# A change to a kernel

A Trainium2 kernel in raw Bass. Each change is traced through the code before it is run; then its result is given, and at the end why.

## The inputs

From the reference program:

~~~python
D_MODEL = 1024
BATCH = 1
SEQ = 512
DEPTH = 2
DEC_BATCH = 8
DEC_SEQ = 8
PAST_LEN = 4096
PAGE_SIZE = 128
N_MIXERS = 2
N_A_LAYERS = (DEPTH + 1) // 2
N_B_LAYERS = DEPTH // 2
HEAD_SIZE = 64
RWKV_HEADS = D_MODEL // HEAD_SIZE
DECAY_LORA = 64
AAA_LORA = 64
GATE_LORA = 128
GN_EPS = 6.4e-4
CONV_WIDTH = 31
LN_EPS = 1e-5
N_KEYS = 128
N_EXPERTS = N_KEYS * N_KEYS
PEER_HEADS = 8
PEER_TOPK = 16
PEER_DQ = 256
PEER_DK_HALF = PEER_DQ // 2
PEER_BLOCK = 128
RMS_EPS = 1e-6
kernel_name = "rwkv7_conformerconv_peer_hybrid_step"
_drawn_inputs = setup_inputs
def setup_inputs(seed: int = 0) -> dict:
    key = jax.random.key(seed)
    ks = iter(jax.random.split(key, 64))
    f32 = jnp.float32
    nrm = lambda shape, scale: jax.random.normal(next(ks), shape, f32) * scale
    D, A, Bn = D_MODEL, N_A_LAYERS, N_B_LAYERS
    H, N = RWKV_HEADS, HEAD_SIZE
    return {
        "x_prompt": nrm((BATCH, SEQ, D), 1.0),
        "x_sample": nrm((DEC_BATCH, DEC_SEQ, D), 1.0),
        "state_wkv": nrm((A, DEC_BATCH, H, N, N), 0.5),
        "state_shift": nrm((A, DEC_BATCH, D), 1.0),
        "state_conv": nrm((Bn, DEC_BATCH, CONV_WIDTH - 1, D), 0.5),
        "rwkv_mu": jax.random.uniform(next(ks), (A, 6, D), f32),
        "rwkv_w_rkv": nrm((A, 3, D, D), D ** -0.5),
        "rwkv_w0": nrm((A, D), 0.5) - 1.0,
        "rwkv_w1": nrm((A, D, DECAY_LORA), D ** -0.5),
        "rwkv_w2": nrm((A, DECAY_LORA, D), 0.5 * DECAY_LORA ** -0.5),
        "rwkv_a0": nrm((A, D), 0.1),
        "rwkv_a1": nrm((A, D, AAA_LORA), D ** -0.5),
        "rwkv_a2": nrm((A, AAA_LORA, D), 0.5 * AAA_LORA ** -0.5),
        "rwkv_g1": nrm((A, D, GATE_LORA), D ** -0.5),
        "rwkv_g2": nrm((A, GATE_LORA, D), GATE_LORA ** -0.5),
        "rwkv_k_k": 0.85 + nrm((A, D), 0.05),
        "rwkv_k_a": 1.0 + nrm((A, D), 0.05),
        "rwkv_r_k": nrm((A, H, N), 0.1),
        "rwkv_ln_w": 1.0 + nrm((A, D), 0.05),
        "rwkv_ln_b": nrm((A, D), 0.01),
        "rwkv_w_o": nrm((A, D, D), D ** -0.5),
        "conv_w_pw1": nrm((Bn, D, 2 * D), D ** -0.5),
        "conv_b_pw1": nrm((Bn, 2 * D), 0.01),
        "conv_w_dw": nrm((Bn, CONV_WIDTH, D), CONV_WIDTH ** -0.5),
        "conv_b_dw": nrm((Bn, D), 0.01),
        "conv_ln_g": 1.0 + nrm((Bn, D), 0.05),
        "conv_ln_b": nrm((Bn, D), 0.01),
        "conv_w_pw2": nrm((Bn, D, D), D ** -0.5),
        "conv_b_pw2": nrm((Bn, D), 0.01),
        "norm_mix": 1.0 + nrm((DEPTH, D), 0.05),
        "norm_ffn": 1.0 + nrm((DEPTH, D), 0.05),
        "peer_w_q": nrm((DEPTH, D, PEER_HEADS * PEER_DQ), D ** -0.5),
        "peer_sub_keys": nrm((DEPTH, PEER_HEADS, 2, N_KEYS, PEER_DK_HALF), PEER_DK_HALF ** -0.5),
        "peer_u": nrm((DEPTH, N_EXPERTS, D), D ** -0.5),
        "peer_v": nrm((DEPTH, N_EXPERTS, D), PEER_HEADS ** -0.5),
        "norm_final": 1.0 + nrm((D,), 0.05),
    }
def setup_inputs(seed=0):
    import zlib
    import numpy as np
    out = dict(_drawn_inputs(seed))
    spreads = {}
    factors = {'rwkv_ln_b': 2.774,
     'conv_b_pw1': 4.516,
     'conv_b_dw': 3.308,
     'conv_ln_b': 4.989,
     'conv_b_pw2': 3.636}
    for name, (base, spread) in spreads.items():
        noise = np.random.default_rng([zlib.crc32(name.encode()), seed]).standard_normal(out[name].shape)
        drawn = base * np.exp(spread * noise) if base else spread * noise
        out[name] = __import__('jax').numpy.asarray(drawn.astype(out[name].dtype))
    for name, factor in factors.items():
        out[name] = (out[name] * factor).astype(out[name].dtype)
    return out
~~~

## The kernel

This version passes the check below. Parts that the changes do not touch are left out, as marked.

~~~python
import concourse.bass as bass
from concourse import mybir
from contextlib import ExitStack
import numpy as np
F32 = mybir.dt.float32
U32 = mybir.dt.uint32
ALU = mybir.AluOpType
ACT = mybir.ActivationFunctionType
AX = mybir.AxisListType
P = 128
D = 1024
C = D // P
T = 512
SB, ST = 8, 8
NS = SB * ST
N = T + NS
HALF = N // 2
NB = T // P
HD = 64
TAPS = 31
PAST = TAPS - 1
HEADS, TOPK, NKEYS = 8, 16, 128
# ... lines 23 to 29 left out
 NMIX0, NMIX1, NFFN0, NFFN1, NFIN, TAP0) = (0, 6, 7, 8, 9, 10, 11, 12, 13, 14, 15, 16, 17, 18,
                                            19, 20, 21, 22, 23, 24)
NPAR = TAP0 + TAPS
class Steps:
    def __init__(self, sem, names, start=0, a_pass_ahead=False):
        self.sem, self.names, self.next = sem, list(names), 0
        self.start = len(self.names) if a_pass_ahead else start
    def value(self, name, i=0):
        return i * len(self.names) + (self.start + self.names.index(name) + 1)
# ... lines 39 to 46 left out
    def at(self, name):
        assert self.names[self.next] == name, (name, self.names[self.next])
        self.next = (self.next + 1) % len(self.names)
        return self.sem
class Region:
    def __init__(self, tensor, at=0):
        self.tensor, self.at = tensor, at
# ... lines 54 to 71 left out
def rmsnorm(nc, K, gain, out, store=None, ahead=()):
    n = K.name()
    act_s = Steps(K.sem(f"{n}_act"), [f"square{c}" for c in range(C)] + ["root"])
# ... lines 75 to 78 left out
    root, inv = K.small[:, 2 * N:3 * N], K.small[:, 3 * N:4 * N]
    with nc.Block() as block:
        @block.scalar
        def _(act):
# ... lines 83 to 87 left out
            act.activation(halves(root), of_banks(K.ps, 0), ACT.Sqrt,
                                      bias=K.eps[:, 0:1], scale=1.0 / D).then_inc(act_s.at("root"), 1)
# ... lines 90 to 99 left out
            dve.wait_ge(act_s.sem, act_s.value("root"))
# ... lines 101 to 190 left out
def wkv(nc, K, I, xm, y_out, hid_wa, hid_g, R, wo_loaded, x_back):
# ... lines 192 to 196 left out
    at, rt, bt, kt = (factors[:, j, :] for j in range(4))
# ... lines 198 to 267 left out
    ps = K.ps
# ... lines 269 to 282 left out
    with nc.Block() as block:
        @block.sync
        def _(sp):
# ... lines 286 to 297 left out
            for j, m in enumerate(weight):
                sp.dma_start(K.w[j], I["w_rkv"][m]).then_inc(wl[j], 16)
            sp.wait_ge(zeroed, 1)
            load_state(0)
            for i in range(C):
                if i < C - 1:
                    for j, name in enumerate(("k1", "r1", "v1")):
                        sp.wait_ge(pe_s.sem, pe_s.value(f"{name}.{i}"))
                        sp.dma_start(K.w[j], I["w_rkv"][3 * (i + 1) + weight[j]]).then_inc(wl[j], 16)
                    sp.wait_ge(act_s.sem, act_s.value(f"k1.{i}"))
                    sp.wait_ge(dve_s.sem, dve_s.value(f"rk.{i}"))
                    sp.dma_start(prm, I["cpar"][i + 1]).then_inc(prm_loaded, 16)
                    sp.wait_ge(pe_s.sem, pe_s.value(f"g.{i}"))
                    sp.dma_start(low2, I["low2"][i + 1]).then_inc(low_loaded, 16)
                else:
                    for j, name in enumerate(("k1", "r1")):
                        sp.wait_ge(pe_s.sem, pe_s.value(f"{name}.{i}"))
                        sp.dma_start(K.w[j], I["w_o"][j]).then_inc(wo_loaded[j], 16)
# ... lines 316 to 320 left out
                for e in range(2):
                    q = of_head(e)
                    sp.dma_start(I["o_wkv_p"][i, q], state[q, q]).then_inc(p_stored, 16)
            sp.wait_ge(dve_s.sem, dve_s.value(f"y.{C - 1}"))
            sp.dma_start(K.x[:, X_EARLY:C, :], I["x"][:, X_EARLY:C, :]).then_inc(x_back, 16)
            store_s_state(C - 1)
            sp.dma_start(K.x[:, 0:X_EARLY, :], I["x"][:, 0:X_EARLY, :]).then_inc(x_back, 16)
# ... lines 328 to 587 left out
        def _(act):
            def decay_and_rate(n, h):
                act.wait_ge(pe_s.sem, pe_s.value(f"wa{h}.{n}"))
                act.activation(sg[:, of_half(h)], ps[:, 2, 0:HALF], ACT.Sigmoid, bias=prm[:, W0:W0 + 1]).then_inc(act_s.at(f"w{h}.{n}"), 1)
                act.activation(av[:, of_half(h)], ps[:, 3, 0:HALF], ACT.Sigmoid, bias=prm[:, A0:A0 + 1]).then_inc(act_s.at(f"a{h}.{n}"), 1)
            def key(n, h):
                act.wait_ge(pe_s.sem, pe_s.value(f"k{h}.{n}"))
                act.activation(k_s[:, of_half(h)], ps[:, 2 + h, 0:HALF], ACT.Copy)
                act.activation(sq[:, of_half(h)], ps[:, 2 + h, 0:HALF], ACT.Square, scale=prm[:, K_K:K_K + 1]).then_inc(act_s.at(f"k{h}.{n}"), 1)
# ... lines 597 to 599 left out
            def key_norm(n, h):
                act.wait_ge(pe_s.sem, pe_s.value(f"n{h}.{n}"))
                act.activation(nrm[:, of_half(h)], ps[:, 2 + h, 0:HALF], ACT.Sqrt).then_inc(act_s.at(f"n{h}.{n}"), 1)
            def value(n, h):
                act.wait_ge(pe_s.sem, pe_s.value(f"v{h}.{n}"))
                act.activation(v_s[:, of_half(h)], ps[:, 2 + h, 0:HALF], ACT.Copy).then_inc(act_s.at(f"v{h}.{n}"), 1)
            def exps(n, part):
# ... lines 607 to 611 left out
                if part == 2:
                    act.activation(e_prev, lprev, ACT.Exp, scale=-KAPPA)
                    act.activation(esc[:, n % 2], sc, ACT.Exp, scale=-KAPPA).then_inc(act_s.at(f"exps.{n}"), 1)
# ... lines 615 to 627 left out
            for i in range(C):
# ... lines 629 to 631 left out
                for e, bank in enumerate((6, 7)):
                    act.wait_ge(pe_s.sem, pe_s.value(f"gram_L{e}.{i}"))
                    act.activation(L[:, e], by_block(ps[:, bank, 0:NB * HD]), ACT.Copy)
                    act.activation(L_low[HD:P, e], by_block(ps[HD:P, bank, NB * HD:2 * NB * HD]), ACT.Copy).then_inc(act_s.at(f"gram_L{e}.{i}"), 1)
# ... lines 636 to 696 left out
                act.activation(ysq, yc, ACT.Square).then_inc(act_s.at(f"ysq.{i}"), 1)
                act.wait_ge(pe_s.sem, pe_s.value(f"var.{i}"))
                act.activation(halves(sd), of_banks(ps, 0), ACT.Sqrt, bias=K.eps[:, 1:2], scale=1.0 / HD).then_inc(act_s.at(f"sd.{i}"), 1)
        @block.vector
        def _(dve):
            tt, ts, stt = dve.tensor_tensor, dve.tensor_scalar, dve.scalar_tensor_tensor
            dve.memset(s_state, 0.0).then_inc(zeroed, 1)
            dve.memset(XT, 0.0)
            def logs(n):
# ... lines 706 to 719 left out
                tt(lprev, cum, sg, ALU.subtract).then_inc(dve_s.at(f"logs.{n}"), 1)
            def rated_key(n):
# ... lines 722 to 724 left out
                stt(out=kf, in0=kf, scalar=1.0, in1=k_s, op0=ALU.add, op1=ALU.mult).then_inc(dve_s.at(f"kf.{n}"), 1)
            def reciprocal(view, part):
                at = slice(part * N // 4, (part + 1) * N // 4)
                dve.reciprocal(view[:, at], view[:, at])
# ... lines 729 to 732 left out
            def unit_key(n):
                dve.drain()
                stt(out=kk, in0=k_s, scalar=prm[:, K_K:K_K + 1], in1=nrm, op0=ALU.mult, op1=ALU.mult).then_inc(dve_s.at(f"kk.{n}"), 1)
            def bonus_terms(n):
                dve.wait_ge(act_s.sem, act_s.value(f"r1.{n}"))
                stt(out=rk, in0=r_s, scalar=prm[:, R_K:R_K + 1], in1=kf, op0=ALU.mult, op1=ALU.mult).then_inc(dve_s.at(f"rk.{n}"), 1)
# ... lines 739 to 747 left out
            def new_sample_state(i):
# ... lines 749 to 751 left out
                tt(s_state, s_state, unsq(esc[:, i % 2, 3 * NB:3 * NB + SB], 2, P), ALU.mult).then_inc(dve_s.at(f"s_state.{i}"), 1)
# ... lines 753 to 781 left out
            for i in range(C):
# ... lines 783 to 786 left out
                tt(halves(bon[i % 2]), of_banks(ps, 2), halves(v_s), ALU.mult).then_inc(dve_s.at(f"bonus.{i}"), 1)
                for e in range(2):
                    dve.wait_ge(pe_s.sem, pe_s.value(f"gram_LT{e}.{i}"))
                    tt(XTd[:, e], by_block(ps[:, 4 + e, 0:NB * HD]), unsq(lev(0, 1), 1, NB), ALU.mult).then_inc(dve_s.at(f"maskLT{e}.{i}"), 1)
                dve.drain()
                for e in range(2):
                    tt(XTd[:, e], XTd[:, e], unsq(K.ident2, 1, NB), ALU.add).then_inc(dve_s.at(f"level0_{e}.{i}"), 1)
                banks = {("G", 0): 0, ("G", 1): 1, ("RB", 0): 2, ("RB", 1): 6, ("RK", 0): 3, ("RK", 1): 7}
                for name, dst, mask in (("G", G, K.m_before), ("RB", RB, K.m_upto), ("RK", RK, K.m_upto)):
                    for e in range(2):
                        dve.wait_ge(pe_s.sem, pe_s.value(f"gram_{name}{e}.{i}"))
                        tt(dst[:, e], by_block(ps[:, banks[name, e], :]), unsq(mask, 1, NB), ALU.mult).then_inc(dve_s.at(f"gram{name}{e}.{i}"), 1)
# ... lines 799 to 801 left out
                for l in range(1, LEVELS):
                    for g in range(2):
                        dve.wait_ge(pe_s.sem, pe_s.value(f"dXT{l}_{g}.{i}"))
                        if l < LEVELS - 1:
                            rows = later(XTd[:, :, 2 * g:2 * g + 2].rearrange("p e b f -> p e (b f)"), l)
                            tt(rows, rows, packed(ps[:, 4 * g:4 * g + 2, D_AT:D_AT + HD], l), ALU.add).then_inc(dve_s.at(f"XT{l}_{g}.{i}"), 1)
# ... lines 808 to 836 left out
                tt(scoT, sLT, unsq(lev(1, 1)[0:NS, 0:NS], 1, 2), ALU.mult).then_inc(dve_s.at(f"s_gram.{i}"), 1)
# ... lines 838 to 843 left out
                tt(sco, sL, unsq(lev(2, 0)[0:NS, 0:NS], 1, 2), ALU.mult).then_inc(dve_s.at(f"s_X1.{i}"), 1)
# ... lines 845 to 848 left out
                tt(sXT, sXT, ps[0:NS, 4, 0:2 * NS].rearrange("p (e f) -> p e f", f=NS), ALU.add).then_inc(dve_s.at(f"s_X2.{i}"), 1)
# ... lines 850 to 857 left out
                tt(sr_tok, s_rows[0:NS, :], ps[0:NS, 4, 0:P], ALU.add).then_inc(dve_s.at(f"s_RT.{i}"), 1)
# ... lines 859 to 870 left out
                tt(uv_exp[0:NS], unsq(su_tok, 1, SB), unsq(K.seq_of[0:NS], 2, P), ALU.mult).then_inc(dve_s.at(f"s_exp.{i}"), 1)
# ... lines 872 to 874 left out
                stt(out=halves(yc), in0=of_banks(ps, 0), scalar=-1.0 / HD, in1=halves(y_s),
                    op0=ALU.mult, op1=ALU.add).then_inc(dve_s.at(f"yc.{i}"), 1)
# ... lines 877 to 908 left out
    def until(self, row):
        while self.now < row:
            yield
def retrieval_and_conv(nc, K, I, wo_loaded, x_back):
# ... lines 913 to 915 left out
    UNITS, WIDTH, FROM = ((0, 1), (2, 3, 4)), (256, 320), (0, 256)
# ... lines 917 to 919 left out
    START = [sum(PICKS[u] for _, _, u in SEQ[:s]) for s in range(len(SEQ) + 1)]
    PASSES = [(p, head) for p in range(4) for head in range(HEADS)]
    FIRST = [SEQ.index((p, head, UNITS[p % 2][0])) for p, head in PASSES]
    PHASE_ROW = [START[FIRST[p * HEADS]] for p in range(4)] + [START[-1]]
    ASK = [START[max(FIRST[q] - LEAD, 0)] - 20 if FIRST[q] > LEAD else -1 for q in range(len(PASSES))]
    STAGES = [(p, u) for p in range(4) for u in UNITS[p % 2]]
    last_of = lambda p, u: SEQ.index((p, HEADS - 1, u))
    R = Region(K.arena)
    h = [R.cut(C, w) for w in WIDTH]
    tok_at, tok = [], []
# ... lines 930 to 932 left out
    cv = [Region(K.arena, tok_at[half]).cut(C, WIDTH[half]) for half in range(2)]
# ... lines 934 to 950 left out
    wb = [R.cut(C, P) for _ in range(2)]
# ... lines 952 to 954 left out
    root, inv, mean = (R.cut(WIDTH[1]) for _ in range(3))
# ... lines 956 to 959 left out
    dotted, diag_ready, row_done = K.sem("dotted"), K.sem("diag_ready"), K.sem("row_done")
    index_ready, topped, exped, shared, staged = (K.sem(x) for x in ("index_ready", "topped", "exped", "shared", "staged"))
    wl = [K.sem(f"w_q{j}") for j in range(2)]
    bl, small, stored, out_stored = ([K.sem(f"bg_w{j}") for j in range(2)], [K.sem(f"conv_state{j}") for j in range(2)],
# ... lines 964 to 967 left out
    each = lambda n, x: [f"{n}.{x}{c}" for c in range(C)]
    rounds = lambda half: 4 if half == 0 else 5
    def turned(n, half, x):
        return [f"{n}.{x}{r}" for r in range(rounds(half) if x != "copy" or half == 0 else 6)]
    TASKS = [("linear", "wA", 0), ("norm", "n0A", 0), ("tok", "k0A", 0),
# ... lines 973 to 980 stand in the diff
            act_names += each(n, "square") + [f"{n}.root"]
            pe_names += each(n, "summed")
            dve_names += each(n, "out")
        if kind == "tok":
            act_names += ([f"{n}.twice"] if half else []) + turned(n, half, "copy")
            pe_names += turned(n, half, "copy")
        if kind == "flush":
            pe_names += turned(n, half, "turn")
            dve_names += turned(n, half, "added")
        if kind == "linear":
            pe_names += each(n, "product")
            dve_names += each(n, "into_x")
        if kind == "conv":
            pe_names += [f"{n}.projected0"] + [f"{n}.{x}" for c in range(C) for x in (f"tapped{c}", f"projected{c + 1}")
                                               if x != f"projected{C}"] + [f"{n}.total"] + each(n, "varied") + each(n, "product")
# ... lines 996 to 1001 stand in the diff
    BANK = (5, 6)
    def cols(half):
        return slice(FROM[half], FROM[half] + WIDTH[half])
    def of_unit(u):
        m = P if u < NB else NS
        return slice(u * P, u * P + m), slice(u * P - FROM[u // 2 if u < NB else 1], u * P - FROM[u // 2 if u < NB else 1] + m)
    def times(p):
        if p == 0:
            return dict(linear=4, norm=4 + 3 * C + 4, tok=4 + 3 * C + 18)
        half = (p + 1) % 2
        t = dict(flush=8)
        t["norm"] = t["flush"] + 2 * rounds(half) + 2
        if p == 3:
            return t
        t["project"] = t["norm"] + 12
# ... lines 1017 to 1023 left out
    with nc.Block() as block:
        @block.sync
        def _(sp):
            tick = Tick()
            def load_query(q):
# ... lines 1029 to 1031 left out
                for j in range(2):
                    if q == 0:
                        sp.wait_ge(pe_b.sem, pe_b.value(f"wA.product{C - 2 + j}"))
                    sp.dma_start(K.w9[j], I["w_q"][p // 2, 2 * head + j]).then_inc(wl[j], 16)
            def conv_loads(n, half, t):
                past, loads = half * 2 * C, [0, 0]
                for c in range(C):
                    yield from tick.until(t["project"] - 8 if c == 0 else t["conv"] + (c - 1) * t["chunk"] + 5)
                    if c:
                        sp.wait_ge(pe_b.sem, pe_b.value(f"{n}.projected{c - 1}"))
                    else:
                        sp.wait_ge(pe_b.sem, pe_b.value(f"{('wB', 'cA')[half]}.product{C - 1}"))
                    for j in range(2):
                        sp.dma_start(wb[j], I["w_pw1"][2 * c + j]).then_inc(bl[j], 16)
                    if half:
                        if c >= 2:
                            sp.wait_ge(dve_b.sem, dve_b.value(f"{n}.tapped{c - 2}"))
                            sp.wait_ge(stored, 32 * (c - 1))
                        sp.dma_start(uss[c % 2][:, :, 0:PAST], I["state_conv"][c]).then_inc(small[c % 2], 16)
# ... lines 1051 to 1053 left out
                sp.wait_ge(pe_b.sem, pe_b.value(f"{n}.projected{C - 1}"))
                if half:
                    store(n, C - 1)
                for c in range(C):
                    if c >= 2:
                        yield from tick.until(t["linear"] + 3 * (c - 2) + 4)
                        sp.wait_ge(pe_b.sem, pe_b.value(f"{n}.product{c - 2}"))
                    sp.dma_start(wb[c % 2], I["w_pw2"][c]).then_inc(bl[c % 2], 16)
            def output_loads(t):
                for c in range(C):
                    if c >= 2:
                        yield from tick.until(t["linear"] + 3 * (c - 2) + 4)
                        sp.wait_ge(pe_b.sem, pe_b.value(f"wB.product{c - 2}"))
                    sp.dma_start(wb[c % 2], I["w_o"][c]).then_inc(bl[c % 2], 16)
            def store(n, c):
                sp.wait_ge(dve_b.sem, dve_b.value(f"{n}.glu{c}"))
                sp.dma_start(I["o_conv_p"][c], ups[c % 2][:, 2 * P:2 * P + PAST]).then_inc(stored, 16)
                sp.dma_start(I["o_conv_s"][c], uss[c % 2][:, :, ST:ST + PAST]).then_inc(stored, 16)
            def store_y(n, half, at):
                yield from tick.until(at)
# ... lines 1074 to 1079 stand in the diff
                    yield from output_loads(t)
                if p in (1, 2):
# ... lines 1082 to 1087 stand in the diff
            load_query(0)
            load_query(1)
            for p in range(4):
                work = beside(p)
                for n in range(PHASE_ROW[p], PHASE_ROW[p + 1]):
                    for q in range(1, len(PASSES) - 1):
                        if n == (ASK[q] + 17 if q > 1 else 0):
                            load_query(q + 1)
                    tick.now = n - PHASE_ROW[p]
                    next(work, None)
# ... lines 1098 to 1107 stand in the diff
            for s, (p, head, u) in enumerate(SEQ):
                pool.wait_ge(index_ready, s + 1)
                for j in range(PICKS[u]):
                    g = START[s] + j
                    pool.wait_ge(row_done, g + 1)
                    pool.indirect_dma_start(ring[:, g % RING, :], None, I["uv"][p // 2],
# ... lines 1114 to 1116 left out
        def _(pe):
            tick = Tick()
            def query(q, j, piece):
                p, head = PASSES[q]
                half = p % 2
                if piece == 0:
                    pe.wait_ge(wl[j], 16 * q + 16)
                    if j == 0 and head == 0:
                        pe.wait_ge(dve_b.sem, dve_b.value(f"{last_out[p]}.out{C - 1}"))
# ... lines 1126 to 1150 left out
            def combine_row(s, j):
# ... lines 1152 to 1154 left out
                if head == 0 and j == 0 and p:
                    freed = {(1, 2): (0, 0), (1, 3): (0, 1), (2, 0): (1, 2), (2, 1): (1, 3), (3, 2): (2, 0), (3, 3): (2, 1),
                             (3, 4): (1, 4)}
                    if (p, u) in freed:
                        pe.wait_ge(staged, STAGES.index(freed[p, u]) + 1)
# ... lines 1160 to 1166 left out
            def norm(n, half, at, free=None):
                for c in range(C):
                    yield from tick.until(at + c // 2)
                    if c == 0 and free:
                        pe.wait_ge(dve_b.sem, dve_b.value(free))
                    pe.wait_ge(act_b.sem, act_b.value(f"{n}.square{c}"))
                    pe.matmul(ps[:, 5, 0:WIDTH[half]], K.ones, cv[half][:, c, :], start=c == 0,
                              stop=c == C - 1).then_inc(pe_b.at(f"{n}.summed{c}"), 1)
            def to_tokens(n, half, at, norm_name):
                yield from tick.until(at)
                pe.wait_ge(dve_b.sem, dve_b.value(f"{norm_name}.out{C - 1}"))
                for i, u in enumerate(UNITS[half]):
                    for e in range(2):
                        r = 2 * i + e
                        yield from tick.until(at + 2 * r + (2 if u == NB else 0))
                        if r >= 2:
                            pe.wait_ge(act_b.sem, act_b.value(f"{n}.copy{r - 2}"))
                        if u == NB:
                            pe.wait_ge(act_b.sem, act_b.value(f"{n}.twice"))
                        for c in range(4):
                            src = h[half][:, 4 * e + c, of_unit(u)[1]] if u < NB else twice[:, 4 * e + c, :]
                            last = pe.transpose(ps[:, BANK[e], c * P:(c + 1) * P], src, K.ident)
                        last.then_inc(pe_b.at(f"{n}.copy{r}"), 1)
            def flush(n, half, at, stage):
                for i, u in enumerate(UNITS[half]):
                    for e in range(2 if u < NB else 1):
                        r = 2 * i + e
                        yield from tick.until(at + 2 * r)
                        pe.wait_ge(staged, STAGES.index((stage, u)) + 1)
                        if r >= 2:
                            pe.wait_ge(dve_b.sem, dve_b.value(f"{n}.added{r - 2}"))
                        for c in range(4):
# ... lines 1199 to 1204 stand in the diff
                    if c >= 2:
                        pe.wait_ge(dve_b.sem, dve_b.value(f"{n}.into_x{c - 2}"))
                    pe.wait_ge(loaded[c % 2], 16 * (before + c // 2) + 16)
                    for k in range(C):
                        yield from tick.until(at + 3 * c + k // 4)
                        last = pe.matmul(ps[:, BANK[c % 2], 0:WIDTH[half]], weights[c % 2][:, k, :], src[:, k, :],
                                         start=k == 0, stop=k == C - 1)
                    last.then_inc(pe_b.at(f"{n}.product{c}"), 1)
            def conv(n, half, t):
# ... lines 1214 to 1217 left out
                def project(c, at):
                    if c:
                        pe.wait_ge(dve_b.sem, dve_b.value(f"{n}.glu{c - 1}"))
                    for j, out in enumerate((ps[:, 5, 0:w], gate)):
                        if j == half and c:
                            yield from tick.until(at + 2)
                            pe.wait_ge(act_b.sem, act_b.value(f"{n}.tap_sum{c - 1}"))
# ... lines 1225 to 1228 left out
                    last.then_inc(pe_b.at(f"{n}.projected{c}"), 1)
                def taps(c, at):
                    pe.wait_ge(act_b.sem, act_b.value(f"{n}.diags{c}"))
                    pe.wait_ge(dve_b.sem, dve_b.value(f"{n}.glu{c}"))
# ... lines 1233 to 1237 left out
                    last.then_inc(pe_b.at(f"{n}.tapped{c}"), 1)
                def add_up(c):
                    pe.wait_ge(dve_b.sem, dve_b.value(f"{n}.tapped{c}"))
                    return pe.matmul(total, K.ones, cv[half][:, c, :], start=c == 0, stop=c == C - 1)
                yield from tick.until(t["project"])
                pe.wait_ge(dve_b.sem, dve_b.value(f"m1{'AB'[half]}.out{C - 1}"))
# ... lines 1244 to 1253 left out
                add_up(C - 1).then_inc(pe_b.at(f"{n}.total"), 1)
                for c in range(C):
                    yield from tick.until(t["ln"] + 4 + c // 2)
                    pe.wait_ge(act_b.sem, act_b.value(f"{n}.square{c}"))
                    pe.matmul(ps[:, 5, 0:w], K.ones, h[half][:, c, :], start=c == 0,
                              stop=c == C - 1).then_inc(pe_b.at(f"{n}.varied{c}"), 1)
                yield from tick.until(t["linear"])
                pe.wait_ge(act_b.sem, act_b.value(f"{n}.silu{C - 1}"))
                yield from linear(n, half, t["linear"], cv[half], wb, bl, half * 12 + C // 2 + C)
            def beside(p):
                t = times(p)
                if p == 0:
                    yield from linear("wB", 1, t["linear"], h[1], wb, bl, 0)
                    yield from norm("n0B", 1, t["norm"], f"wB.into_x{C - 1}")
                    yield from to_tokens("k0B", 1, t["tok"], "n0B")
                    return
                half = (p + 1) % 2
                x = "AB"[half]
                f = f"f{(p - 1) // 2}{x}"
                yield from flush(f, half, t["flush"], p - 1)
# ... lines 1274 to 1279 stand in the diff
                yield from norm(f"n1{x}", half, t["norm2"], f"c{x}.into_x{C - 1}")
                yield from to_tokens(f"k1{x}", half, t["tok"], f"n1{x}")
            tick.now = 10 ** 6
            for _ in linear("wA", 0, 0, h[0], K.w, wo_loaded, 0):
                pass
            for _ in norm("n0A", 0, 0, f"wA.into_x{C - 1}"):
                pass
            for row in range(15):
                ask(0, row)
            for _ in to_tokens("k0A", 0, 0, "n0A"):
                pass
            for row in range(15):
                ask(1, row)
            for p in range(4):
                work = beside(p)
                for s in range(len(SEQ)):
                    if SEQ[s][0] != p:
                        continue
                    for j in range(PICKS[SEQ[s][2]]):
                        combine_row(s, j)
                        n = START[s] + j
                        for q in range(2, len(PASSES)):
                            ask(q, n - ASK[q])
                        tick.now = n - PHASE_ROW[p]
                        next(work, None)
# ... lines 1305 to 1314 stand in the diff
            def take_query(q, j):
                w = WIDTH[PASSES[q][0] % 2]
                act.wait_ge(ask_pe.sem, ask_pe.value(f"q{j}_{q}"))
                last = act.activation(q_sb[:, j, 0:w], ps[:, 7, 0:w], ACT.Copy)
                if PASSES[q][0] % 2:
                    last = act.activation(q_sb[:, j, w:w + NS], ps[:, 7, w - NS:w], ACT.Copy)
                last.then_inc(ask_act.at(f"q{j}_{q}"), 1)
            def take_scores(q, name, u, n):
                p, head = PASSES[q]
                act.wait_ge(ask_pe.sem, ask_pe.value(f"{name}{q}"))
                if p >= 2 or head:
                    before = (p, head - 1, u + n - 1) if head else (p - 2, HEADS - 1, u + n - 1)
                    act.wait_ge(topped, SEQ.index(before) + 1)
# ... lines 1328 to 1345 left out
            def pair(s, j):
# ... lines 1347 to 1357 left out
                for k in range(2):
                    c = (g + k) % COLS
                    act.wait_ge(row_done, g + k + 1 + RING - DIAGS)
                    act.activation(diag[:, (g + k) % DIAGS, :], K.ident2, ACT.Copy, scale=coef[:, c:c + 1]).then_inc(diag_ready, 1)
            def stage(p, u):
                s = last_of(p, u)
                act.wait_ge(row_done, RING + START[s] + PICKS[u])
                if u < NB:
                    act.activation(tok[p % 2][:, u % 2, :].rearrange("p (a b) -> p a b", a=2),
                                   ps[:, 2 * (u % 2):2 * (u % 2) + 2, :], ACT.Copy).then_inc(staged, 1)
                else:
                    act.activation(tok[1][:, 2, 0:512], ps[:, 4, :], ACT.Copy).then_inc(staged, 1)
            def norm(n, half, at, x_ready):
                for c in range(C):
                    yield from tick.until(at + c // 2)
                    act.wait_ge(dve_b.sem, dve_b.value(x_ready(c)))
                    act.activation(cv[half][:, c, :], K.x[:, c, cols(half)], ACT.Square).then_inc(act_b.at(f"{n}.square{c}"), 1)
                yield from tick.until(at + 6)
# ... lines 1376 to 1381 stand in the diff
                    act.wait_ge(dve_b.sem, dve_b.value(f"{norm_name}.out{C - 1}"))
                    act.activation(twice.rearrange("p c (e f) -> p c e f", e=2),
                                   unsq(h[1][:, :, 2 * P:2 * P + NS], 2, 2), ACT.Copy).then_inc(act_b.at(f"{n}.twice"), 1)
                for i, u in enumerate(UNITS[half]):
                    for e in range(2):
                        r = 2 * i + e
                        yield from tick.until(at + 2 * r + 3 + (2 if u == NB else 0))
                        act.wait_ge(pe_b.sem, pe_b.value(f"{n}.copy{r}"))
                        act.activation(tok[half][:, i, e * 512:(e + 1) * 512], ps[:, BANK[e], :],
                                       ACT.Copy).then_inc(act_b.at(f"{n}.copy{r}"), 1)
            def conv(n, half, t):
# ... lines 1393 to 1395 left out
                for c in range(C):
                    at = t["conv"] + (c - 1) * t["chunk"]
                    for k in range(PE_TAPS):
                        yield from tick.until(t["project"] if c == 0 else at + 5 + k // 4)
                        if k == 0 and c:
                            act.wait_ge(pe_b.sem, pe_b.value(f"{n}.tapped{c - 1}"))
                        last = act.activation(tap_diags[:, k, :], K.ident2, ACT.Copy, scale=K.par[:, TAP0 + k, c:c + 1])
                    last.then_inc(act_b.at(f"{n}.diags{c}"), 1)
                    yield from tick.until(t["project"] + 6 if c == 0 else at + 10)
                    act.wait_ge(pe_b.sem, pe_b.value(f"{n}.projected{c}"))
                    if c:
                        act.wait_ge(dve_b.sem, dve_b.value(f"{n}.glu{c - 1}"))
                    act.activation(sg[:, 0:w], gate_in, ACT.Sigmoid, bias=K.par[:, B_PG, c:c + 1]).then_inc(act_b.at(f"{n}.gated{c}"), 1)
                    yield from tick.until(at + t["chunk"] + 4)
                    act.wait_ge(pe_b.sem, pe_b.value(f"{n}.tapped{c}"))
                    act.activation(cv[half][:, c, 0:2 * P], part, ACT.Identity,
                                   bias=K.par[:, B_DW, c:c + 1]).then_inc(act_b.at(f"{n}.tap_sum{c}"), 1)
                for c in range(C):
                    yield from tick.until(t["ln"] + 4 + c // 2)
                    act.wait_ge(dve_b.sem, dve_b.value(f"{n}.centred{c}"))
                    act.activation(h[half][:, c, :], cv[half][:, c, :], ACT.Square).then_inc(act_b.at(f"{n}.square{c}"), 1)
                yield from tick.until(t["ln"] + 10)
                act.wait_ge(pe_b.sem, pe_b.value(f"{n}.varied{C - 1}"))
                act.activation(root[:, 0:w], ps[:, 5, 0:w], ACT.Sqrt, bias=K.eps[:, 2:3], scale=1.0 / D).then_inc(act_b.at(f"{n}.root"), 1)
                for c in range(C):
                    yield from tick.until(t["ln"] + 14 + c // 2)
                    act.wait_ge(dve_b.sem, dve_b.value(f"{n}.scaled{c}"))
                    act.activation(cv[half][:, c, :], cv[half][:, c, :], ACT.Silu, bias=K.par[:, CLN_B, c:c + 1],
                                   scale=K.par[:, CLN_G, c:c + 1]).then_inc(act_b.at(f"{n}.silu{c}"), 1)
            def beside(p):
                t = times(p)
                if p == 0:
                    yield from norm("n0B", 1, t["norm"], lambda c: f"wB.into_x{c}")
                    yield from to_tokens("k0B", 1, t["tok"], "n0B")
                    return
                half = (p + 1) % 2
                x = "AB"[half]
# ... lines 1433 to 1438 stand in the diff
                yield from norm(f"n1{x}", half, t["norm2"], lambda c: f"c{x}.into_x{C - 1}")
                yield from to_tokens(f"k1{x}", half, t["tok"], f"n1{x}")
            tick.now = 10 ** 6
            for _ in norm("n0A", 0, 0, lambda c: f"wA.into_x{c}"):
                pass
            for row in range(18):
                ask(0, row)
            for _ in to_tokens("k0A", 0, 0, "n0A"):
                pass
# ... lines 1448 to 1451 left out
            for p in range(4):
                work = beside(p)
                for s in range(len(SEQ)):
# ... lines 1455 to 1457 left out
                    for j in range(0, picks, 2):
# ... lines 1459 to 1468 left out
                            ask(q, n - ASK[q])
                            ask(q, n + 1 - ASK[q])
                        tick.now = n + 1 - PHASE_ROW[p]
                        next(work, None)
                tick.now = 10 ** 6
# ... lines 1474 to 1481 stand in the diff
            tick = Tick()
            def top16(lists):
                for values, work, out_v, out_i in lists:
                    dve.max(out_v[:, 0:8], values)
                dve.drain()
# ... lines 1487 to 1543 left out
            def dot(s, j):
                p, head, u = SEQ[s]
                g = START[s] + j
                if head == 0 and j == 0 and u in (0, 2):
                    n = ("k0A", "k0B", "k1A", "k1B")[p]
                    dve.wait_ge(act_b.sem, act_b.value(turned(n, p % 2, "copy")[-1]))
                dve.wait_ge(here[g % RING], (g // RING + 1) * 16)
                row = ring[:, g % RING, 0:D]
                stt(out=row, in0=row, scalar=1.0, in1=tok[p % 2][:, UNITS[p % 2].index(u), :], op0=ALU.mult, op1=ALU.mult,
                    accum_out=dots[:, g % COLS:g % COLS + 1]).then_inc(dotted, 1)
            def norm(n, half, at, gain):
                w = WIDTH[half]
                yield from tick.until(at + 8)
                dve.wait_ge(act_b.sem, act_b.value(f"{n}.root"))
                dve.reciprocal(inv[:, 0:w], root[:, 0:w])
                dve.drain()
                for c in range(C):
                    yield from tick.until(at + 9 + c // 2)
                    stt(out=h[half][:, c, :], in0=K.x[:, c, cols(half)], scalar=K.par[:, gain, c:c + 1], in1=inv[:, 0:w],
                        op0=ALU.mult, op1=ALU.mult).then_inc(dve_b.at(f"{n}.out{c}"), 1)
            def linear(n, half, at, bias=None):
                for c in range(C):
                    yield from tick.until(at + 3 * c + 4)
                    dve.wait_ge(pe_b.sem, pe_b.value(f"{n}.product{c}"))
                    if n == "wA" and c == 0:
                        dve.wait_ge(x_back, 32)
                    dst = K.x[:, c, cols(half)]
# ... lines 1571 to 1576 stand in the diff
                        r = 2 * i + e
                        yield from tick.until(at + 2 * r + 3)
                        dve.wait_ge(pe_b.sem, pe_b.value(f"{n}.turn{r}"))
                        got = ps[:, BANK[r % 2], :].rearrange("p (c t) -> p c t", t=P)
                        to = u * P + e * HD
                        for k in range(2):
                            dst = K.x[:, 4 * k:4 * k + 4, to:to + HD]
                            last = tt(dst, dst, got[:, :, k * HD:(k + 1) * HD], ALU.add)
                        last.then_inc(dve_b.at(f"{n}.added{r}"), 1)
            def conv(n, half, t):
                w = WIDTH[half]
                def glu(c, up, us):
                    dve.wait_ge(act_b.sem, act_b.value(f"{n}.gated{c}"))
                    how = dict(scalar=K.par[:, B_PA, c:c + 1], op0=ALU.add, op1=ALU.mult)
                    if half == 0:
                        stt(out=up[:, PAST:], in0=ps[:, 5, 0:2 * P], in1=sg[:, 0:2 * P], **how).then_inc(dve_b.at(f"{n}.glu{c}"), 1)
                        dve.drain()
                        dve.tensor_copy(carry[:, c, :], up[:, 2 * P:])
                    else:
# ... lines 1596 to 1600 left out
                        stt(out=us[:, :, PAST:], in0=ps[:, 5, 2 * P:w].rearrange("p (b t) -> p b t", t=ST),
                            in1=sg[:, 2 * P:w].rearrange("p (b t) -> p b t", t=ST), **how).then_inc(dve_b.at(f"{n}.glu{c}"), 1)
# ... lines 1603 to 1615 left out
                for c in range(C):
# ... lines 1617 to 1628 left out
                    dve.wait_ge(act_b.sem, act_b.value(f"{n}.tap_sum{c}"))
# ... lines 1630 to 1635 left out
                    last.then_inc(dve_b.at(f"{n}.tapped{c}"), 1)
                at = t["ln"]
                yield from tick.until(at + 3)
                dve.wait_ge(pe_b.sem, pe_b.value(f"{n}.total"))
                ts(mean[:, 0:w], ps[:, 6 if half == 0 else 4, 0:w], 1.0 / D, None, ALU.mult)
                dve.drain()
                for c in range(C):
                    yield from tick.until(at + 3 + c // 4)
                    tt(cv[half][:, c, :], cv[half][:, c, :], mean[:, 0:w], ALU.subtract).then_inc(dve_b.at(f"{n}.centred{c}"), 1)
                yield from tick.until(at + 12)
                dve.wait_ge(act_b.sem, act_b.value(f"{n}.root"))
                dve.reciprocal(root[:, 0:w], root[:, 0:w])
                dve.drain()
                for c in range(C):
                    yield from tick.until(at + 13 + c // 4)
                    tt(cv[half][:, c, :], cv[half][:, c, :], root[:, 0:w], ALU.mult).then_inc(dve_b.at(f"{n}.scaled{c}"), 1)
                yield from linear(n, half, t["linear"], B_P2)
            def beside(p):
                t = times(p)
                if p == 0:
                    yield from linear("wB", 1, t["linear"])
                    yield from norm("n0B", 1, t["norm"], NFFN0)
                    return
                half = (p + 1) % 2
                x = "AB"[half]
# ... lines 1661 to 1666 stand in the diff
                yield from norm(f"n1{x}", half, t["norm2"], NFFN1)
            tick.now = 10 ** 6
            for _ in linear("wA", 0, 0):
                pass
            for _ in norm("n0A", 0, 0, NFFN0):
                pass
# ... lines 1673 to 1678 left out
            for p in range(4):
                work = beside(p)
                for s in range(len(SEQ)):
# ... lines 1682 to 1684 left out
                    for j in range(picks):
# ... lines 1686 to 1689 left out
                        if j in when and s + LEAD < len(SEQ):
                            if j != when[0]:
                                dve.drain()
                            choose(s + LEAD, when.index(j))
                        tick.now = START[s] + j - PHASE_ROW[p]
                        next(work, None)
# ... lines 1696 to 1705 stand in the diff
        sb = lambda name, shape: ctx.enter_context(nc.sbuf_tensor(name, shape, F32))[tuple(slice(None) for _ in shape)]
        self.x = sb("x", [P, C, N])
        self.par = sb("par", [P, NPAR, C])
        self.cst = sb("cst", [P, CST_COLS])
        self.level = sb("level", [P, 2 * LEVELS, P])
        self.wbuf = sb("wbuf", [P, 3 * (C + 1), P])
        self.eps = sb("eps", [P, 3])
        self.bias_cols = sb("bias_cols", [P, 2])
        self.arena = sb("arena", [P, ARENA])
        self.ps = ctx.enter_context(nc.psum_tensor("psum", [P, 8, 512], F32))[:, :, :]
        cut = Region(self.cst)
        self.ident, self.ones, self.headones = cut.cut(P), cut.cut(P), cut.cut(P)
# ... lines 1718 to 1730 left out
def build(nc, I):
    with ExitStack() as ctx:
        K = Kernel(nc, ctx)
# ... lines 1734 to 1736 left out
        K.small = K.arena[:, ARENA - 4 * N:ARENA]
# ... lines 1738 to 1740 left out
        R = Region(K.arena, work)
# ... lines 1742 to 1745 left out
        K.low, K.shift, K.new_shift = X.cut(C, 2 * P), X.cut(C, SB), X.cut(C, 1 + SB)
        low_loaded = K.sem("low1_loaded")
        rmsnorm(nc, K, NMIX0, h, ahead=[(K.low, I["low1"], low_loaded), (K.shift, I["shift"], low_loaded)])
# ... lines 1749 to 1771 left out
def kernel(**inputs):
# ... lines 1773 to 1785 left out
    par = np.stack(rows).reshape(NPAR, C, P)
# ... lines 1787 to 1816 left out
    I = {k: nc.dram_tensor(f"in_{k}", v.shape, F32, kind="ExternalInput").ap() for k, v in arrays.items()}
    I |= {k: nc.dram_tensor(f"out_{k}", s, F32, kind="ExternalOutput").ap() for k, s in outs.items()}
    I["uv"] = I["uv0"], I["uv1"]
    build(nc, I)
    got = run_bass_kernel_spmd(nc, [{f"in_{k}": con(v) for k, v in arrays.items()}], core_ids=[0]).results[0]
# ... lines 1822 to 1831 left out
~~~

## The check

Each version is built for the chip and then run in the instruction-level simulator with its race detector on. The run must end, and the outputs must be finite and agree with the reference within bounds. A version can fail by a data race, a semaphore race, a deadlock, NaN or inf, wrong values, a read of memory that it has not written, or a refusal by the build. The simulator fills memory that was never written with NaN and refuses most reads of bytes that still belong to an earlier tile.

## Change 1, to the kernel above

~~~diff
--- before.py
+++ after.py
@@ -973,8 +973,7 @@
              ("linear", "wB", 1), ("norm", "n0B", 1), ("tok", "k0B", 1),
              ("flush", "f0A", 0), ("norm", "m1A", 0), ("conv", "cA", 0), ("norm", "n1A", 0), ("tok", "k1A", 0),
              ("flush", "f0B", 1), ("norm", "m1B", 1), ("conv", "cB", 1), ("norm", "n1B", 1), ("tok", "k1B", 1),
-             ("flush", "f1A", 0), ("norm", "zA", 0),
-             ("flush", "f1B", 1), ("norm", "zB", 1)]
+             ("flush", "f1A", 0), ("norm", "zA", 0)]
     pe_names, act_names, dve_names = [], [], []
     for kind, n, half in TASKS:
         if kind == "norm":
@@ -996,6 +995,13 @@
             act_names += [f"{n}.{x}{c}" for c in range(C) for x in ("diags", "gated", "tap_sum")] + each(n, "square") + [f"{n}.root"] + each(n, "silu")
             dve_names += [f"{n}.{x}{c}" for c in range(C) for x in ("glu", "tapped")]
             dve_names += each(n, "centred") + each(n, "scaled") + each(n, "into_x")
+    pe_names += ["f1B.turn0", "f1B.turn1", "zB2.summed", "f1B.turn2", "f1B.turn3", "f1B.turn4", "zB3.summed", "zB4.summed"]
+    act_names += ["zB2.square", "zB2.root", "zB3.square", "zB4.square", "zB3.root", "zB4.root"]
+    dve_names += ["f1B.added0", "f1B.added1", "zB2.out", "f1B.added2", "f1B.added3", "f1B.added4", "zB3.out", "zB4.out"]
+    END = PHASE_ROW[4] - PHASE_ROW[3]
+    TURNS = {2: (0, 1), 3: (2, 3), NB: (4,)}
+    SUM_BANK = {2: 7, 3: 0, NB: 1}
+    squared = {2: wb[0], 3: wb[1], NB: wb[0][:, :, 0:NS]}
     pe_b, act_b, dve_b = Steps(K.sem("bg_pe"), pe_names), Steps(K.sem("bg_act"), act_names), Steps(K.sem("bg_dve"), dve_names)
     last_out = ("n0A", "n0B", "n1A", "n1B")
     ps = K.ps
@@ -1074,6 +1080,9 @@
                 for c in range(C):
                     sp.wait_ge(dve_b.sem, dve_b.value(f"{n}.out{c}"))
                     sp.dma_start(I["o_y"][:, c, cols(half)], h[half][:, c, :]).then_inc(out_stored, 16)
+            def store_unit(u):
+                sp.wait_ge(dve_b.sem, dve_b.value(f"zB{u}.out"))
+                sp.dma_start(I["o_y"][:, :, of_unit(u)[0]], h[1][:, :, of_unit(u)[1]]).then_inc(out_stored, 16)
             def beside(p):
                 t = times(p)
                 if p == 0:
@@ -1082,6 +1091,8 @@
                     yield from conv_loads("cA" if p == 1 else "cB", p - 1, t)
                 if p == 3:
                     yield from store_y("zA", 0, t["norm"] + 14)
+                    yield from tick.until(END - 2)
+                    store_unit(2)
             for c in range(2, C):
                 sp.wait_ge(pe_b.sem, pe_b.value(f"wA.product{c - 2}"))
                 sp.dma_start(K.w[c % 2], I["w_o"][c]).then_inc(wo_loaded[c % 2], 16)
@@ -1098,10 +1109,10 @@
                 tick.now = 10 ** 6
                 for _ in work:
                     pass
-            for _ in store_y("zB", 1, 0):
-                pass
+            store_unit(3)
+            store_unit(NB)
             sp.wait_ge(stored, 32 * C)
-            sp.wait_ge(out_stored, 32 * C)
+            sp.wait_ge(out_stored, 16 * (C + 3))
         @block.gpsimd
         def _(pool):
             pool.memset(spare, 0.0).then_inc(row_done, RING)
@@ -1199,6 +1210,24 @@
                             at_col = (4 * e + c) * P
                             last = pe.transpose(ps[:, BANK[r % 2], c * P:(c + 1) * P], tok[half][:, i, at_col:at_col + P], K.ident)
                         last.then_inc(pe_b.at(f"{n}.turn{r}"), 1)
+            def turn_unit(u, at):
+                for r in TURNS[u]:
+                    yield from tick.until(at + 2 * (r - TURNS[u][0]))
+                    pe.wait_ge(staged, STAGES.index((3, u)) + 1)
+                    if r < 2:
+                        pe.wait_ge(act_b.sem, act_b.value("zA.root"))
+                    else:
+                        pe.wait_ge(dve_b.sem, dve_b.value(f"f1B.added{r - 2}"))
+                    for c in range(4):
+                        at_col = (4 * (r % 2) + c) * P
+                        last = pe.transpose(ps[:, BANK[r % 2], c * P:(c + 1) * P], tok[1][:, u - 2, at_col:at_col + P], K.ident)
+                    last.then_inc(pe_b.at(f"f1B.turn{r}"), 1)
+            def sum_unit(u, at):
+                yield from tick.until(at)
+                pe.wait_ge(act_b.sem, act_b.value(f"zB{u}.square"))
+                for c in range(C):
+                    last = pe.matmul(ps[:, SUM_BANK[u], 0:squared[u].shape[-1]], K.ones, squared[u][:, c, :], start=c == 0, stop=c == C - 1)
+                last.then_inc(pe_b.at(f"zB{u}.summed"), 1)
             def linear(n, half, at, src, weights, loaded, before):
                 for c in range(C):
                     yield from tick.until(at + 3 * c)
@@ -1274,6 +1303,8 @@
                 end = f"{f}.added{rounds(half) - 1}"
                 if p == 3:
                     yield from norm(f"z{x}", half, t["norm"], end)
+                    yield from turn_unit(2, END - 16)
+                    yield from sum_unit(2, END - 8)
                     return
                 yield from norm(f"m1{x}", half, t["norm"], end)
                 yield from conv(f"c{x}", half, t)
@@ -1305,10 +1336,12 @@
                 tick.now = 10 ** 6
                 for _ in work:
                     pass
-            for _ in flush("f1B", 1, 0, 3):
-                pass
-            for _ in norm("zB", 1, 0, f"f1B.added{rounds(1) - 1}"):
-                pass
+            for u in (3, NB):
+                for _ in turn_unit(u, 0):
+                    pass
+            for u in (3, NB):
+                for _ in sum_unit(u, 0):
+                    pass
         @block.scalar
         def _(act):
             tick = Tick()
@@ -1376,6 +1409,16 @@
                 act.wait_ge(pe_b.sem, pe_b.value(f"{n}.summed{C - 1}"))
                 act.activation(root[:, 0:WIDTH[half]], ps[:, 5, 0:WIDTH[half]], ACT.Sqrt, bias=K.eps[:, 0:1],
                                scale=1.0 / D).then_inc(act_b.at(f"{n}.root"), 1)
+            def square_unit(u, at):
+                yield from tick.until(at)
+                act.wait_ge(dve_b.sem, dve_b.value(f"f1B.added{TURNS[u][-1]}"))
+                act.activation(squared[u], K.x[:, :, of_unit(u)[0]], ACT.Square).then_inc(act_b.at(f"zB{u}.square"), 1)
+            def root_unit(u, at):
+                yield from tick.until(at)
+                act.wait_ge(pe_b.sem, pe_b.value(f"zB{u}.summed"))
+                cols_h = of_unit(u)[1]
+                act.activation(root[:, cols_h], ps[:, SUM_BANK[u], 0:cols_h.stop - cols_h.start], ACT.Sqrt, bias=K.eps[:, 0:1],
+                               scale=1.0 / D).then_inc(act_b.at(f"zB{u}.root"), 1)
             def to_tokens(n, half, at, norm_name):
                 yield from tick.until(at)
                 if half:
@@ -1433,6 +1476,8 @@
                 end = f"f{(p - 1) // 2}{x}.added{rounds(half) - 1}"
                 if p == 3:
                     yield from norm(f"z{x}", half, t["norm"], lambda c: end)
+                    yield from square_unit(2, END - 9)
+                    yield from root_unit(2, END - 7)
                     return
                 yield from norm(f"m1{x}", half, t["norm"], lambda c: end)
                 yield from conv(f"c{x}", half, t)
@@ -1474,8 +1519,10 @@
                 for _ in work:
                     pass
             stage(3, NB)
-            for _ in norm("zB", 1, 0, lambda c: f"f1B.added{rounds(1) - 1}"):
-                pass
+            for step in (square_unit, root_unit):
+                for u in (3, NB):
+                    for _ in step(u, 0):
+                        pass
         @block.vector
         def _(dve):
             tt, ts, stt = dve.tensor_tensor, dve.tensor_scalar, dve.scalar_tensor_tensor
@@ -1571,6 +1618,27 @@
                     add = 0.0 if bias is None else K.par[:, bias, c:c + 1]
                     stt(out=dst, in0=ps[:, BANK[c % 2], 0:WIDTH[half]], scalar=add, in1=dst,
                         op0=ALU.add, op1=ALU.add).then_inc(dve_b.at(f"{n}.into_x{c}"), 1)
+            def add_unit(u, at):
+                for r in TURNS[u]:
+                    yield from tick.until(at + 2 * (r - TURNS[u][0]))
+                    dve.wait_ge(pe_b.sem, pe_b.value(f"f1B.turn{r}"))
+                    got = ps[:, BANK[r % 2], :].rearrange("p (c t) -> p c t", t=P)
+                    to = u * P + r % 2 * HD
+                    for k in range(2):
+                        dst = K.x[:, 4 * k:4 * k + 4, to:to + HD]
+                        last = tt(dst, dst, got[:, :, k * HD:(k + 1) * HD], ALU.add)
+                    last.then_inc(dve_b.at(f"f1B.added{r}"), 1)
+            def scale_unit(u, at):
+                yield from tick.until(at)
+                cols_x, cols_h = of_unit(u)
+                dve.wait_ge(act_b.sem, act_b.value(f"zB{u}.root"))
+                dve.reciprocal(inv[:, cols_h], root[:, cols_h])
+                dve.drain()
+                for c in range(C):
+                    yield from tick.until(at + 1 + c // 4)
+                    last = stt(out=h[1][:, c, cols_h], in0=K.x[:, c, cols_x], scalar=K.par[:, NFIN, c:c + 1], in1=inv[:, cols_h],
+                               op0=ALU.mult, op1=ALU.mult)
+                last.then_inc(dve_b.at(f"zB{u}.out"), 1)
             def flush(n, half, at):
                 for i, u in enumerate(UNITS[half]):
                     for e in range(2 if u < NB else 1):
@@ -1661,6 +1729,8 @@
                 yield from flush(f"f{(p - 1) // 2}{x}", half, t["flush"])
                 if p == 3:
                     yield from norm(f"z{x}", half, t["norm"], NFIN)
+                    yield from add_unit(2, END - 13)
+                    yield from scale_unit(2, END - 5)
                     return
                 yield from norm(f"m1{x}", half, t["norm"], NMIX1)
                 yield from conv(f"c{x}", half, t)
@@ -1696,10 +1766,10 @@
                 tick.now = 10 ** 6
                 for _ in work:
                     pass
-            for _ in flush("f1B", 1, 0):
-                pass
-            for _ in norm("zB", 1, 0, NFIN):
-                pass
+            for step in (add_unit, scale_unit):
+                for u in (3, NB):
+                    for _ in step(u, 0):
+                        pass
 class Kernel:
     def __init__(self, nc, ctx):
         self.nc, self.ctx, self.phases = nc, ctx, 0
~~~

### Trace

1. Hunks in order.
 - TASKS loses `("flush", "f1B", 1)` and `("norm", "zB", 1)`.
 - Names are added by hand. END, TURNS, SUM_BANK (7, 0, 1) and `squared` (views of `wb[0]`, `wb[1]`) are added.
 - Sync: `store_unit` on `h[1]` and `o_y`; the final wait becomes `16 * (C + 3)`; `store_unit(2)` at END-2.
 - Tensor: `turn_unit` on banks 5 and 6; `sum_unit` on banks 7, 0, 1; unit 2 at END-16 and END-8; units 3 and 4 in the tail.
 - Scalar: `square_unit` and `root_unit` on `K.x`, `squared`, `root`; END-9, END-7 and the tail.
 - Vector: `add_unit` and `scale_unit` on `K.x`, `inv`, `h[1]`; END-13, END-5 and the tail.

2. Does each engine's issue order match its names, given `assert self.names[self.next] == name`? NB = 512/128 = 4, so `f"zB{u}"` gives zB2, zB3, zB4.
 - Tensor: after zA come turn0, turn1, zB2.summed in the phase. The tail runs both `turn_unit` calls (turn2, turn3, turn4), then zB3.summed and zB4.summed. This matches.
 - Scalar: zB2.square, zB2.root; tail square 3, square 4, root 3, root 4. This matches.
 - Vector: added0, added1, zB2.out; tail added2, added3, added4, zB3.out, zB4.out. This matches.

3. Indices of the unit forms.
 - `of_unit(2)` is x 256:384 and h 0:128. Unit 3 is 384:512 and 128:256. Unit 4 is 512:576 and 256:320. `root` and `inv` are 320 wide, so all fit.
 - In the transpose, r = 0..4 has r%2 equal to the former e, with e = 0 for r = 4. `tok[1][:, u - 2, ...]` gives 0, 1, 2, the former i.
 - `to = u * P + r % 2 * HD` equals the form kept in `flush`. For r = 4 the target starts at 512, and k = 0, 1 cover the eight chunks over 64 columns. The values are those of the removed flush.

4. Banks 5 and 6: can turn0 or turn1 overwrite something still to be read?
 - For r < 2 the tensor queue waits `act_b.value("zA.root")`. That activation is the reader of bank 5.
 - Bank 6 last held f1A.turn3, read by f1A.added3. The zA `norm` on the tensor queue waits on `free`, which is that name, before turn1.
 - r = 2 waits added0, r = 3 waits added1 and r = 4 waits added2: the same bank's previous reader each time. The linking waits are all present.

5. Bank 7 also holds `q_sb` sources and perhaps scores. Is it free at END-8?
 - The last query starts 20 rows before START[FIRST[31]-LEAD], and its ask rows precede pass 31. Its scalar copies are therefore earlier in the scalar queue than zB2.square, which `sum_unit` awaits. ScalarE is strict FIFO.
 - Some score lines are left out, but the printed `take_scores` runs on the scalar queue as well.
 - Banks 0 and 1 held unit 2's sums. `stage(3, 2)` reads them, and the tail's `turn_unit(3)` waits for staged 9, past unit 2's 8. Units 3 and 4 use banks 2, 3 and 4. The Trainium skill's PSUM page makes any two engines on one bank and quadrant a collision; none is left unordered here.

6. `squared` aliases `wb`. Could a weight load or matmul still use it?
 - The last loads are cB's w_pw2 in phase 2; in phase 3 the sync queue runs only `store_y` and `store_unit`. cB's products were read before f1B.turn0 on the tensor queue, and square 2 waits for added1, which follows turn1.
 - Square 4 rewrites `wb[0]` columns 0:64 after `root_unit(2)` waited for zB2.summed, so that matmul has finished reading.
 - `cv[1]`, which shares space with `tok[1]`, is no longer written by the last norm. This closes safely.

7. `root` and `inv` are shared with zA.
 - zA on the vector queue reads `root[:, 0:256]` at about row 26 and then `inv`. zB2.root writes `root[:, 0:128]` only after square 2, which awaited added1, issued on the vector queue after all zA outs. VectorE is strict FIFO, and the increment covers it.
 - `inv` is rewritten by the vector engine itself only after its wait on the zB root, whose chain goes back through square to an added issued after all zA outs.
 - The reciprocal has `dve.drain()` before `inv` is used.
 - `K.x` from `add_unit` is read by `scale_unit` after the zB root wait, whose chain square <- added supplies the semaphore against the stale same-engine read.

8. `h[1]` is the moving operand of phase 3's queries and the source of the earlier `twice`. `scale_unit(2)` waits for zB2.root <- zB2.summed, issued after every query on the tensor queue, where matmuls complete in program order. `store_unit` waits `zB{u}.out`, attached to the last of eight writes. The other units touch other columns, so a store in flight is not overwritten.

9. Do the ticks deadlock? Work runs after the row's own combine, pair or dot.
 - turn0: tensor END-16. added0: vector END-13. turn1: tensor END-14. added1: vector END-11.
 - square: scalar tick n+1 = END-9, after the pair END-10, END-9. It needs vector row END-11, which needs tensor row END-14, whose diags were issued earlier.
 - summed: tensor END-8, needing the square and the diag of END-8. The scalar queue issues that pair after the square and before root, whose tick END-7 follows pair END-8, END-7.
 - root waits tensor row END-8, whose diag has been issued. The vector's END-5 waits for root, and the pairs up to END-7 need dots no later than END-7, already done.
 - The same three-row lag is in the passing `flush`.

10. turn0 also waits staged 8, from `stage(3, 2)`. Its place in the scalar loop is left out. SEQ is ordered by head, and unit 2's last segment is followed by units 3 and 4 of head 7. With plausible picks of 16 and 8 (the PICKS line is left out) unit 2 ends near END-24, eight rows ahead. In phases 1 and 2 `flush` starts at row 8 on units staged just before, so such slack is in keeping with the printed timing. A cycle is not shown by any printed line.

11. Stores: zA adds 8 × 16, the units 3 × 16, total 176 = `16 * (C + 3)`. Only the final wait uses the count, so no intermediate value can be met by mixed increments. `o_y[:, :, cols]` and `h[1][:, :, cols]` are both 128 × 8 × width, partition first.

12. Operand rules: the activation reads SBUF [P, 8, 128] or [P, 8, 64] into the same shape. The matmul writes 128 or 64 fp32 columns in one bank, eight chunks with `start` at 0 and one group open in that bank. Sqrt reads PSUM with `K.eps[:, 0:1]`, the RMS column used by the other norms. The drain call added mid-loop orders the reciprocal before the reads of `inv` and otherwise only stalls.

13. Weighing: names, indices, banks, aliases and counts all close. What remains is the unseen stage position and the unseen bank-7 score use, both possible faults only. The riskiest new access is the sum in bank 7 at END-8, closed by `pe.wait_ge(act_b.sem, act_b.value(f"zB{u}.square"))`. The forecast is that the version passes.

Verdict before the run: it passes the check (chance of passing: 81 in 100).

### Result

The version passed the check. It also gave the right result on a Trainium2 chip.

## Why change 1 passed

A near version failed with a data race:

~~~text
RaceCondition: Single-core race (core 0)
READ(arena) without proper synchronization with prior op WRITE(arena) which is Activation instruction #4026, but this READ is only synchronized with Activation instructions through #4014.
Prior Instruction I-27370 : ACT Activation wait:S[bg_dve]>=167 out=[dt.float32@arena_set+6656:[[41450, 128], [320, 8], [1, 128]]] in=[dt.float32@x_set+256:[[4608, 128], [576, 8], [1, 128]], 0, 1, 0] func=ActivationFunctionType.Square  update:S[bg_act]++1
[cut]
~~~

From that version to this one:

~~~diff
--- before.py
+++ after.py
@@ -1002,4 +1002,5 @@
     TURNS = {2: (0, 1), 3: (2, 3), NB: (4,)}
     SUM_BANK = {2: 7, 3: 0, NB: 1}
+    squared = {2: wb[0], 3: wb[1], NB: wb[0][:, :, 0:NS]}
     pe_b, act_b, dve_b = Steps(K.sem("bg_pe"), pe_names), Steps(K.sem("bg_act"), act_names), Steps(K.sem("bg_dve"), dve_names)
     last_out = ("n0A", "n0B", "n1A", "n1B")
@@ -1225,7 +1226,6 @@
                 yield from tick.until(at)
                 pe.wait_ge(act_b.sem, act_b.value(f"zB{u}.square"))
-                cols_x, cols_h = of_unit(u)
                 for c in range(C):
-                    last = pe.matmul(ps[:, SUM_BANK[u], 0:cols_h.stop - cols_h.start], K.ones, cv[1][:, c, cols_h], start=c == 0, stop=c == C - 1)
+                    last = pe.matmul(ps[:, SUM_BANK[u], 0:squared[u].shape[-1]], K.ones, squared[u][:, c, :], start=c == 0, stop=c == C - 1)
                 last.then_inc(pe_b.at(f"zB{u}.summed"), 1)
             def linear(n, half, at, src, weights, loaded, before):
@@ -1413,6 +1413,5 @@
                 yield from tick.until(at)
                 act.wait_ge(dve_b.sem, dve_b.value(f"f1B.added{TURNS[u][-1]}"))
-                cols_x, cols_h = of_unit(u)
-                act.activation(cv[1][:, :, cols_h], K.x[:, :, cols_x], ACT.Square).then_inc(act_b.at(f"zB{u}.square"), 1)
+                act.activation(squared[u], K.x[:, :, of_unit(u)[0]], ACT.Square).then_inc(act_b.at(f"zB{u}.square"), 1)
             def root_unit(u, at):
                 yield from tick.until(at)
~~~

The place most likely to break is the unit 2 square, issued at `END - 9` while phase 3 rows are still running. `cv[1]` is cut at `tok_at[half]`, so it lies on `tok[1]`, and `dot` still reads `tok[p % 2][:, UNITS[p % 2].index(u), :]` for the remaining units.

The near version wrote `cv[1][:, :, cols_h]`. Its message shows that write: a Square of `x_set+256`, which is unit 2, into `arena_set+6656` as eight runs of 128 with step 320. Those runs reach to 2368 floats past the base, so beyond unit 2's 1024 and across units 3 and 4. The printed part of the message names no reader instruction. It is likely a `dot` on the Vector engine, synchronized only through #4014, before #4026. `turn2` is unlikely, since it waits for a later `staged`.

The line that keeps this version right is `squared = {2: wb[0], 3: wb[1], NB: wb[0][:, :, 0:NS]}`. `wb` gets no load in phase 3, and cB's products come earlier on the tensor queue.

In the kernel before the change, "zB" also squared into `cv[1]`, but only after its last `added`, when every dot was done.

Rule: scratch must not overlay a live buffer (code and message).

The trace in hindsight. Step 6 decided it: it saw that the squares lie on `wb`, closed `wb[0]` reuse by zB2.summed, and noted that `cv[1]` shares space with `tok[1]`. It did not name the dots as readers, and step 13 ranked bank 7 as riskiest instead.

Step 6 is false at "the sync queue runs only `store_y` and `store_unit`": the phase loop also calls `load_query(q + 1)`, which loads `K.w9`, not `wb`; the conclusion stands.

Recounts hold: staged 8, 9, 10; 128 + 48 = 176; row 18 + 8 = 26; the lag of 3.

Steps 5, 8, 9 and 10 rest partly on left-out lines (score lines, query operands, loop heads, picks). The run settles the stage position and the unseen use of bank 7 for this build.

To carry over. When tail work is moved to overlap a loop, check each scratch buffer it writes against every region cut at the same offset, and find the last reader of the overlaid bytes, as for `cv[1]` on `tok[1]`.
